# A change to a kernel

A Trainium2 kernel in raw Bass. Each change is traced through the code before it is run; then its result is given, and at the end why.

## The inputs

From the reference program:

~~~python
D_MODEL = 1024
BATCH = 1
SEQ = 512
DEPTH = 2
N_EVEN = (DEPTH + 1) // 2
N_ODD = DEPTH // 2
S5_WIDTH = D_MODEL // 2
S5_GROUP = 16
S5_GROUPS = S5_WIDTH // S5_GROUP
S5_STATE = 64
S5_DT_MIN = 1e-3
S5_DT_MAX = 1e-1
CONV_WIDTH = D_MODEL // 2
CONV_K = 31
MIX_IN = S5_WIDTH + 2 * CONV_WIDTH
MIX_WIDTH = S5_WIDTH + CONV_WIDTH
HEAD_DIM = 64
N_Q_HEADS = D_MODEL // HEAD_DIM
N_KV_HEADS = 2
Q_PER_KV = N_Q_HEADS // N_KV_HEADS
QKV_WIDTH = (N_Q_HEADS + 2 * N_KV_HEADS) * HEAD_DIM
WINDOW = 128
ROPE_THETA = 500000.0
ROPE_DIM = HEAD_DIM // 4
PEER_HEADS = 8
PEER_N_KEYS = 128
PEER_N_EXPERTS = PEER_N_KEYS * PEER_N_KEYS
PEER_QUERY_DIM = 256
PEER_HALF = PEER_QUERY_DIM // 2
PEER_TOPK = 16
PEER_TOKEN_BLOCK = 128
NORM_EPS = 1e-6
kernel_name = "hybrid_s5_conv_swa_peer"
~~~

The reference program's inputs, by name, type and shape:

~~~text
x: float32 [1, 512, 1024]
norm_mix: float32 [2, 1024]
norm_ffn: float32 [2, 1024]
norm_final: float32 [1024]
mix_w_in: float32 [1, 1024, 1536]
s5_lambda_re: float32 [1, 32, 64]
s5_lambda_im: float32 [1, 32, 64]
s5_log_step: float32 [1, 32]
s5_b_re: float32 [1, 32, 64, 16]
s5_b_im: float32 [1, 32, 64, 16]
s5_c_re: float32 [1, 32, 16, 64]
s5_c_im: float32 [1, 32, 16, 64]
s5_d: float32 [1, 32, 16]
s5_w_glu: float32 [1, 512, 512]
conv_dw_w: float32 [1, 31, 512]
conv_dw_b: float32 [1, 512]
conv_ln_g: float32 [1, 512]
conv_ln_b: float32 [1, 512]
mix_w_out: float32 [1, 1024, 1024]
attn_w_qkv: float32 [1, 1024, 1280]
attn_b_qkv: float32 [1, 1280]
attn_sinks: float32 [1, 16]
attn_w_o: float32 [1, 1024, 1024]
peer_w_q: float32 [2, 1024, 2048]
peer_sub_keys: float32 [2, 8, 2, 128, 128]
peer_u: float32 [2, 16384, 1024]
peer_v: float32 [2, 16384, 1024]
~~~

## The kernel

This version passes the check below. Parts that the changes do not touch are left out, as marked.

~~~python
import concourse.bass as bass
from concourse import mybir
from concourse.alu_op_type import AluOpType
from contextlib import ExitStack
import math
import numpy as np
P = 128
F32 = mybir.dt.float32
I32 = mybir.dt.int32
U32 = mybir.dt.uint32
F32R = mybir.dt.float32r
ALU = AluOpType
ACT = mybir.ActivationFunctionType
AX_X = mybir.AxisListType.X
SEQ, DM = 512, 1024
NB = SEQ // P
KD = DM // P
EPS = 1e-6
S5_W, S5_G, S5_H, S5_P = 512, 32, 16, 64
NST = S5_G * S5_P // P
UT = S5_W // P
CONV_K = 31
NH, NKV, HD, ROT = 16, 2, 64, 8
QKV = (NH + 2 * NKV) * HD
NEG = -1.0e30
PH, PK, TOPK = 8, 128, 16
NEXP = PK * PK
NQT = 2 * PH
class Chain:
    def __init__(self, eng, sem):
        self.eng, self.sem, self.n = eng, sem, 0
    def link(self, ins):
        self.n += 1
        ins.then_inc(self.sem, 1)
        self.eng.wait_ge(self.sem, self.n)
class Sems:
    def __init__(self, nc, ctx, tag):
        self.nc, self.ctx, self.tag, self.made = nc, ctx, tag, []
    def __call__(self, name):
        s = self.nc.alloc_semaphore(self.tag + name)
        self.made.append(s)
        return s
    def block(self):
        self.ctx.callback(self.clear)
        return self.ctx.enter_context(self.nc.Block())
    def clear(self):
        self.nc.clear_and_free_semaphores(self.made)
        self.nc.all_engine_barrier()
def bc(ap, shape):
    return ap.broadcast_to(shape)
class Norm:
    def __init__(self, sem, tag, x, h, hT, stat, g, tp, ident):
        self.x, self.h, self.hT, self.stat, self.g, self.tp, self.ident = x, h, hT, stat, g, tp, ident
        self.squares, self.mean_ready = sem(tag + "_squares"), sem(tag + "_mean_ready")
        self.root, self.rstd_ready = sem(tag + "_root"), sem(tag + "_rstd_ready")
        self.g_loaded, self.h_ready = sem(tag + "_g_loaded"), sem(tag + "_h_ready")
        self.turned, self.hT_ready = sem(tag + "_turned"), sem(tag + "_hT_ready")
    def act_sums(self, act, b, x_ready, value):
        act.wait_ge(x_ready, value)
        act.activation(self.h[:, b, :], self.x[:, b, :], ACT.Square,
                       accum_out=self.stat[:, 0, b:b + 1]).then_inc(self.squares, 1)
        act.wait_ge(self.mean_ready, b + 1)
        act.activation(self.stat[:, 2, b:b + 1], self.stat[:, 1, b:b + 1], ACT.Sqrt).then_inc(self.root, 1)
    def dve_scale(self, dve, b):
        dve.wait_ge(self.squares, b + 1)
        dve.tensor_scalar(self.stat[:, 1, b:b + 1], self.stat[:, 0, b:b + 1], 1.0 / DM, EPS, ALU.mult, ALU.add)\
           .then_inc(self.mean_ready, 1)
        dve.wait_ge(self.root, b + 1)
        dve.reciprocal(self.stat[:, 3, b:b + 1], self.stat[:, 2, b:b + 1]).then_inc(self.rstd_ready, 1)
        dve.wait_ge(self.rstd_ready, b + 1)
        if b == 0:
            dve.wait_ge(self.g_loaded, 16)
        dve.scalar_tensor_tensor(self.h[:, b, :], self.x[:, b, :], self.stat[:, 3, b:b + 1], self.g,
                                 ALU.mult, ALU.mult).then_inc(self.h_ready, 1)
    def pe_turn(self, pe, b):
        pe.wait_ge(self.h_ready, b + 1)
        for n in (2 * b, 2 * b + 1):
            if n >= 2:
                pe.wait_ge(self.hT_ready, n - 1)
            for q in range(4):
                k = 4 * (n % 2) + q
                mm = pe.transpose(self.tp[n % 2][:, q, :], self.h[:, b, k * P:(k + 1) * P], self.ident)
            mm.then_inc(self.turned, 1)
    def act_take(self, act, b):
        for n in (2 * b, 2 * b + 1):
            act.wait_ge(self.turned, n + 1)
            half = n % 2
            act.copy(self.hT[:, 4 * half:4 * half + 4, b * P:(b + 1) * P], self.tp[half]).then_inc(self.hT_ready, 1)
    def act_all(self, act, x_ready, values):
        for b in range(NB):
            self.act_sums(act, b, x_ready, values[b])
            if b:
                self.act_take(act, b - 1)
        self.act_take(act, NB - 1)
def hybrid_mixer(nc, D, x, h, hT, low, stat, ident, loaded, iota):
    with ExitStack() as ctx:
        def sb(name, shape, dt=F32):
            return ctx.enter_context(nc.sbuf_tensor(name, shape, dt))
        sem = Sems(nc, ctx, "m0_")
        late = h[:, :, :].rearrange("p b (two t) -> p (b two) t", two=2)
        yg, cv = late[:, 0:4, :], late[:, 4:8, :]
        PAD = CONV_K - 1
        vpad_lo, diag_lo = low
        wring = sb("m0_wring", [P, 4, 1024])
        uT = sb("m0_uT", [P, UT, SEQ])
        vpad = [sb("m0_vpad", [P, UT, PAD + SEQ], F32R), vpad_lo]
        gsg = sb("m0_gsg", [P, 2, SEQ])
        g = gsg[:, :, :].rearrange("p a t -> p (a t)")
        ec = sb("m0_ec", [P, NST, SEQ])
        w_out = ec[:, :, :].rearrange("p (k two) t -> p k (two t)", two=2)
        es = sb("m0_es", [P, NST, SEQ])
        work = sb("m0_work", [P, 16, SEQ])
        tmp_c = work[:, 0:4, :].rearrange("p a t -> p (a t)")
        tmp_s = work[:, 4:8, :].rearrange("p a t -> p (a t)")
        rot = work[:, 0:4, :]
# ... lines 116 to 122 left out
        pv = sb("m0_pv", [P, 40, NST])
# ... lines 124 to 126 left out
        cw_hi, cw_lo = sb("m0_cw_hi", [P, UT, CONV_K], F32R), sb("m0_cw_lo", [P, UT, CONV_K])
        ones = sb("m0_ones", [P, P])
        bank = [ctx.enter_context(nc.psum_tensor(f"m0_ps{i}", [P, SEQ], F32)) for i in range(8)]
        tp = [bank[6][:, :].rearrange("p (a b) -> p a b", a=4), bank[7][:, :].rearrange("p (a b) -> p a b", a=4)]
        s_par = sem("params_loaded")
        s_win = [sem(f"weight_tile{i}_loaded") for i in range(4)]
        s_wuse = sem("weight_tiles_used")
        s_chain = sem("dve_chain")
        s_sin_in = sem("angle_reduced")
        s_sin = sem("sines_ready")
        s_pow = sem("powers_ready")
# ... lines 138 to 141 left out
        s_z = sem("z_tile_done")
        s_zact, s_zdve = sem("z_tile_taken_by_act"), sem("z_tile_taken_by_dve")
# ... lines 144 to 149 left out
        s_vlo, s_cw = sem("conv_input_split"), sem("taps_split")
# ... lines 151 to 161 left out
        s_iota = sem("iota_ready")
        s_x = [sem(f"x{b}_loaded") for b in range(NB)]
        s_wout = sem("w_out_loaded")
        N = Norm(sem, "n", x, h, hT, stat, g, tp, ident[:, :])
        tp2 = [bank[i][:, :].rearrange("p (a b) -> p a b", a=4) for i in range(2)]
        N2 = Norm(sem, "n2", x, h, hT, stat, g, tp2, ident[:, :])
        NZ = 12
        zcol = [0, 1, 2, 3] + [c for i in range(UT) for c in (8 + i, 4 + i)]
# ... lines 170 to 172 left out
        def skip(dve, c):
            dve.wait_ge(s_cmm, 4 * (c + 1))
            dve.scalar_tensor_tensor(yg[:, c, :], uT[:, c, :], dcol[:, 0, c:c + 1], bank[4 + c % 2][:, :],
                                     ALU.mult, ALU.add).then_inc(s_yd, 1)
        @block.sync
        def _(sp_):
            for b in range(NB):
                sp_.dma_start(x[:, b, :], D["x"][b * P:(b + 1) * P, :]).then_inc(s_x[b], 16)
            sp_.dma_start(ident[:, :], D["ident"]).then_inc(loaded, 16)
            sp_.dma_start(g, D["g_mix"][0:1, :].to_broadcast([P, DM])).then_inc(N.g_loaded, 16)
            for dst, src in ((sp[:, :, :], D["s5_scal"]), (bT[:, :, :, :], D["s5_bT"]), (cT[:, :, :, :], D["s5_cT"]),
                             (dcol[:, :, :], D["chan_cols"]), (cw[:, :, :], D["conv_w"])):
                sp_.dma_start(dst, src).then_inc(s_par, 16)
            for n in range(NZ + 2):
                if n >= 4:
                    sp_.wait_ge(s_wuse, n - 3)
                slot = wring[:, n % 4, :]
                if n < NZ:
                    dst, src = slot.rearrange("p (k c) -> p k c", k=KD), win[zcol[n]]
                else:
                    dst, src = slot.rearrange("p (k c) -> p k c", k=2), wglu[:, 2 * (n - NZ):2 * (n - NZ) + 2, :]
                sp_.dma_start(dst, src).then_inc(s_win[n % 4], 16)
            sp_.wait_ge(s_pd, 2 * NST)
            sp_.dma_start(w_out, D["w_out"].rearrange("(k p) c -> p k c", p=P)).then_inc(s_wout, 16)
            sp_.wait_ge(s_sout, UT)
            sp_.dma_start(g, D["g_ffn"][0:1, :].to_broadcast([P, DM])).then_inc(N2.g_loaded, 16)
        @block.gpsimd
        def _(pool):
# ... lines 201 to 206 left out
            pool.wait_ge(s_cw, 1)
            pool.tensor_tensor(cw_lo[:, :, :], cw[:, :, :], cw_hi[:, :, :], ALU.subtract).then_inc(s_cw, 1)
            pool.wait_ge(s_cw, 2)
            ch = Chain(pool, s_poolc)
# ... lines 211 to 227 left out
            def make_diag(upto):
                nonlocal done
                for q in range(done, upto):
                    if q >= 8:
                        pool.wait_ge(s_tap, q - 7)
                    for part, c in ((0, cw_hi), (1, cw_lo)):
                        pool.tensor_scalar(diag[part][:, q % 8, :], ident[:, :],
                                           c[:, q // CONV_K, q % CONV_K:q % CONV_K + 1], 1.0,
                                           ALU.mult, ALU.mult).then_inc(s_diag, 1)
                done = upto
            pool.wait_ge(s_z, NZ)
            for part in range(2):
                pool.tensor_scalar(vpad[part][:, :, 0:PAD], bc(ident[:, 0:PAD].unsqueeze(1), [P, UT, PAD]), 0.0, 1.0,
# ... lines 241 to 249 left out
        def _(act):
            for b in range(NB):
                N.act_sums(act, b, s_x[b], 16)
                if b:
                    N.act_take(act, b - 1)
            N.act_take(act, NB - 1)
            act.wait_ge(s_sin_in, 1)
            act.activation(pv[:, 20, :], pv[:, 15, :], ACT.Sin).then_inc(s_sin, 1)
            act.activation(pv[:, 21, :], pv[:, 15, :], ACT.Sin, scale=0.5).then_inc(s_sin, 1)
            for n in range(UT):
                act.wait_ge(s_z, n + 1)
                act.copy(uT[:, n, :], bank[n % 4][:, :]).then_inc(s_zact, 1)
            for i in range(UT):
                act.wait_ge(s_z, 4 + 2 * i + 1)
                if i >= 2:
                    act.wait_ge(s_zdve, i - 1)
                act.activation(gsg[:, i % 2, :], bank[(4 + 2 * i) % 4][:, :], ACT.Sigmoid).then_inc(s_zact, 1)
            for i in range(UT):
                act.wait_ge(s_tap, CONV_K * (i + 1))
                act.activation(cv[:, i, :], bank[6][:, :], ACT.Identity, bias=dcol[:, 1, i:i + 1]).then_inc(s_cv, 1)
                act.wait_ge(s_yd, i + 1)
                act.activation(yg[:, i, :], yg[:, i, :], ACT.Gelu).then_inc(s_yg, 1)
            for i in range(UT):
                act.wait_ge(s_cen, i + 1)
                act.activation(rot[:, i, :], cv[:, i, :], ACT.Square).then_inc(s_sq, 1)
            for i in range(UT):
                act.wait_ge(s_glu, i + 1)
                if i >= 2:
                    act.wait_ge(s_sout, i - 1)
                act.activation(gsg[:, i % 2, :], bank[i % 4][:, :], ACT.Sigmoid).then_inc(s_gs, 1)
            act.wait_ge(s_vr, 1)
            act.activation(st[:, 0, 0, :], st[:, 0, 1, :], ACT.Sqrt).then_inc(s_sd, 1)
            for i in range(UT):
                act.wait_ge(s_yn, i + 1)
                act.activation(hT[:, 4 + i, :], cv[:, i, :], ACT.Silu, bias=dcol[:, 3, i:i + 1],
                               scale=dcol[:, 2, i:i + 1]).then_inc(s_lnout, 1)
            N2.act_all(act, s_xr, [2, 4, 6, 8])
        @block.vector
        def _(dve):
            ch = Chain(dve, s_chain)
            def V(i):
                return pv[:, i, :]
            def ts(o, a, s1, s2, op0, op1=ALU.bypass):
                ch.link(dve.tensor_scalar(o, a, s1, s2, op0, op1))
            def tt(o, a, b, op):
                ch.link(dve.tensor_tensor(o, a, b, op))
            def stt(o, a, s, b, op0, op1):
                ch.link(dve.scalar_tensor_tensor(o, a, s, b, op0, op1))
            MAGIC = 12582912.0
            def exp_small(o, a, n, r, t):
                ts(t, a, -87.0, 88.0, ALU.max, ALU.min)
                ts(n, t, 1.0 / math.log(2.0), MAGIC, ALU.mult, ALU.add)
                ts(n, n, MAGIC, None, ALU.subtract)
                stt(r, n, -0.693359375, t, ALU.mult, ALU.add)
                stt(r, n, 2.12194440e-4, r, ALU.mult, ALU.add)
                ts(t, r, 1.0 / math.factorial(8), None, ALU.mult)
                for q in range(7, 0, -1):
                    stt(t, t, 1.0 / math.factorial(q), r, ALU.add, ALU.mult)
                ts(t, t, 1.0, None, ALU.add)
                ts(n.bitcast(I32), n, 127.0, 8388608.0, ALU.add, ALU.mult)
                tt(o, t, n, ALU.mult)
            for b in range(NB):
                N.dve_scale(dve, b)
            dve.wait_ge(s_par, 80)
            lre, lim = sp[:, 0, :], sp[:, 1, :]
            exp_small(V(0), sp[:, 2, :], V(1), V(2), V(3))
            tt(V(4), lre, V(0), ALU.mult)
# ... lines 317 to 324 left out
            stt(V(13), V(11), -c2, V(12), ALU.mult, ALU.add)
            stt(V(14), V(11), -c3, V(13), ALU.mult, ALU.add)
            dve.tensor_scalar(V(15), V(14), 3.1415925, -3.1415925, ALU.min, ALU.max).then_inc(s_sin_in, 1)
            dve.wait_ge(s_sin, 2)
            stt(V(22), V(21), -2.0, V(21), ALU.mult, ALU.mult)
            ts(pw[:, 0, 0, :], V(22), 1.0, None, ALU.add)
            ts(pw[:, 1, 0, :], V(20), 1.0, None, ALU.mult)
            for j in range(8):
                tt(V(23), pw[:, 0, j, :], pw[:, 0, j, :], ALU.mult)
                tt(V(24), pw[:, 1, j, :], pw[:, 1, j, :], ALU.mult)
                tt(pw[:, 0, j + 1, :], V(23), V(24), ALU.subtract)
                stt(pw[:, 1, j + 1, :], pw[:, 0, j, :], 2.0, pw[:, 1, j, :], ALU.mult, ALU.mult)
            dve.memset(ec[:, :, 0:1], 1.0).then_inc(s_first, 1)
            dve.memset(es[:, :, 0:1], 0.0).then_inc(s_first, 1)
            dve.sem_inc(s_pow, 1)
            dve.wait_ge(s_first, 2)
            for j in range(9):
                n = 1 << j
                for a, m in ([(0, n)] if n <= 128 else [(o, 128) for o in range(0, n, 128)]):
# ... lines 344 to 349 left out
                    ch.n += 2
                    dve.wait_ge(s_chain, ch.n)
                    tt(ec[:, :, n + a:n + a + m], ec[:, :, n + a:n + a + m], t, ALU.subtract)
                dve.sem_inc(s_ec, 1)
            ts(V(25), V(5), -1.0, None, ALU.add)
            tt(V(26), V(5), V(22), ALU.mult)
            tt(V(27), V(25), V(26), ALU.add)
            tt(V(28), V(5), V(20), ALU.mult)
# ... lines 358 to 375 left out
            tt(cc[:, 2, :, :], cT[:, 1, :, :], kr, ALU.mult)
            stt(cc[:, 2, :, :], cc[:, 2, :, :], -1.0, cc[:, 1, :, :], ALU.mult, ALU.subtract)
            dve.sem_inc(s_coef, 1)
            for i in range(UT):
                dve.wait_ge(s_zact, UT + i + 1)
                dve.wait_ge(s_z, 4 + 2 * i + 2)
                dve.tensor_tensor(cv[:, i, :], bank[(5 + 2 * i) % 4][:, :], gsg[:, i % 2, :], ALU.mult)\
                   .then_inc(s_zdve, 1)
                dve.wait_ge(s_zdve, i + 1)
                dve.tensor_copy(vpad[0][:, i, PAD:], cv[:, i, :]).then_inc(s_vlo, 1)
            dve.wait_ge(s_vlo, UT)
            for i in range(UT):
                dve.tensor_tensor(vpad[1][:, i, PAD:], cv[:, i, :], vpad[0][:, i, PAD:], ALU.subtract)\
                   .then_inc(s_vlo, 1)
            def states(k):
                dve.wait_ge(s_pd, 2 * (k + 1))
                dve.wait_ge(s_pp, 2 * (k + 1))
                for o, a, op in ((0, 3, ALU.subtract), (2, 1, ALU.add)):
                    dve.tensor_tensor(pr[:, k % 2, o, :], pr[:, k % 2, o, :], pr[:, k % 2, a, :], op).then_inc(s_h, 1)
            dve.wait_ge(s_es, 9)
            for k in range(NST):
                mag = bc(pv[:, 5, k:k + 1], [P, SEQ])
                vre, vim = bank[2 * (k % 2)], bank[2 * (k % 2) + 1]
                dve.wait_ge(s_v, k + 1)
                dve.tensor_tensor(rot[:, 0, :], vre[:, :], ec[:, k, :], ALU.mult).then_inc(s_chain, 1)
                dve.tensor_tensor(rot[:, 1, :], vim[:, :], es[:, k, :], ALU.mult).then_inc(s_chain, 1)
                dve.tensor_tensor(rot[:, 2, :], vim[:, :], ec[:, k, :], ALU.mult).then_inc(s_chain, 1)
                dve.tensor_tensor(rot[:, 3, :], vre[:, :], es[:, k, :], ALU.mult).then_inc(s_chain, 1)
                dve.wait_ge(s_chain, ch.n + 2)
                dve.tensor_tensor(rot[:, 0, :], rot[:, 0, :], rot[:, 1, :], ALU.add).then_inc(s_chain, 1)
                dve.wait_ge(s_chain, ch.n + 4)
                dve.tensor_tensor(rot[:, 2, :], rot[:, 2, :], rot[:, 3, :], ALU.subtract).then_inc(s_chain, 1)
                dve.sem_inc(s_vused, 1)
                dve.wait_ge(s_chain, ch.n + 5)
                if k >= 2:
                    dve.wait_ge(s_pp, 2 * (k - 1))
                dve.tensor_tensor_scan(st[:, k % 2, 0, :], mag, rot[:, 0, :], 0.0, ALU.mult, ALU.add).then_inc(s_state, 1)
                dve.wait_ge(s_chain, ch.n + 6)
                dve.tensor_tensor_scan(st[:, k % 2, 1, :], mag, rot[:, 2, :], 0.0, ALU.mult, ALU.add).then_inc(s_state, 1)
                ch.n += 6
                if k >= 2:
# ... lines 417 to 428 left out
            for i in range(UT):
                dve.tensor_tensor(cv[:, i, :], cv[:, i, :], bank[6][:, :], ALU.subtract).then_inc(s_cen, 1)
            for i in range(UT):
                dve.wait_ge(s_gs, i + 1)
                dve.tensor_tensor(hT[:, i, :], yg[:, i, :], gsg[:, i % 2, :], ALU.mult).then_inc(s_sout, 1)
            dve.wait_ge(s_var, 1)
            dve.tensor_scalar(st[:, 0, 1, :], bank[7][:, :], EPS, None, ALU.add).then_inc(s_vr, 1)
# ... lines 436 to 438 left out
            for i in range(UT):
                dve.tensor_tensor(cv[:, i, :], cv[:, i, :], st[:, 1, 0, :], ALU.mult).then_inc(s_yn, 1)
            for n in range(2 * NB):
                dve.wait_ge(s_o, n + 1)
# ... lines 443 to 448 left out
        def _(pe):
            pe.wait_ge(loaded, 16)
            for b in range(NB):
                N.pe_turn(pe, b)
            pe.wait_ge(N.hT_ready, 2 * NB)
            for n in range(NZ):
                pe.wait_ge(s_win[n % 4], 16 * (n // 4 + 1))
                if n >= 4:
                    m = n - 4
                    if m < 4:
                        pe.wait_ge(s_zact, m + 1)
                    elif m % 2 == 0:
                        pe.wait_ge(s_zact, 4 + (m - 4) // 2 + 1)
                    else:
                        pe.wait_ge(s_zdve, (m - 5) // 2 + 1)
                w = wring[:, n % 4, :].rearrange("p (k c) -> p k c", k=KD)
                for k in range(KD):
                    mm = pe.matmul(bank[n % 4][:, :], w[:, k, :], hT[:, k, :], start=(k == 0), stop=(k == KD - 1))
                mm.then_inc(s_z, 1)
                pe.wait_ge(s_z, n + 1)
                pe.sem_inc(s_wuse, 1)
            def inputs(k):
                if k == 0:
                    pe.wait_ge(s_zact, 2 * UT)
                    pe.wait_ge(s_zdve, UT)
                if k >= 2:
                    pe.wait_ge(s_vused, k - 1)
                c, r = k // 4, 32 * (k % 4)
                for part in range(2):
                    mm = pe.matmul(bank[2 * (k % 2) + part][:, :], bT[r:r + 32, part, c, :], uT[r:r + 32, c, :],
                                   start=True, stop=True, tile_position=(r, 0))
                mm.then_inc(s_v, 1)
            def outputs(k):
                c, r = k // 4, 32 * (k % 4)
                if k == 0:
                    pe.wait_ge(s_coef, 1)
                if k % 4 == 0 and c >= 2:
                    pe.wait_ge(s_yd, c - 1)
                pe.wait_ge(s_h, 2 * (k + 1))
                for part in range(2):
                    mm = pe.matmul(bank[4 + c % 2][r:r + 32, :], cc[:, 2 * part, k, :], pr[:, k % 2, 2 * part, :],
                                   start=(part == 0), stop=(part == 1), tile_position=(0, r))
                mm.then_inc(s_cmm, 1)
# ... lines 492 to 495 left out
            for k in range(NST):
                if k + 1 < NST:
                    inputs(k + 1)
                while taps < min(8 * (k + 1), UT * CONV_K):
# ... lines 500 to 502 left out
                    if j == 0:
                        pe.wait_ge(s_vlo, UT + i + 1)
                    pe.wait_ge(s_diag, 2 * (taps + 1))
                    for w, v in ((0, 0), (1, 0), (0, 1)):
# ... lines 507 to 519 left out
            for q in range(2):
                pe.wait_ge(s_win[(NZ + q) % 4], 16 * ((NZ + q) // 4 + 1))
            for i in range(UT):
                for k in range(UT):
# ... lines 524 to 530 left out
            def project(o, ks):
                b, half = o // 2, o % 2
                for k in ks:
                    mm = pe.matmul(bank[o][:, :], hT[:, k, b * P:(b + 1) * P], w_out[:, k, half * 512:(half + 1) * 512],
                                   start=(k == 0), stop=(k == KD - 1))
                if k == KD - 1:
                    mm.then_inc(s_o, 1)
# ... lines 538 to 556 left out
def peer(nc, D, layer, x, h, hT, stat, ident, iota, g_next, out=None):
    tag = f"p{layer}_"
    R = 8
    with ExitStack() as ctx:
        def sb(name, shape, dt=F32):
            return ctx.enter_context(nc.sbuf_tensor(tag + name, shape, dt))
        def two(name, shape, dt=F32):
            return [sb(f"{name}{p}", shape, dt) for p in range(2)]
        sem = Sems(nc, ctx, tag)
# ... lines 566 to 568 left out
        S = sb("S", [P, NB, 2, PK])
# ... lines 570 to 582 left out
        bankA = ctx.enter_context(nc.psum_tensor(tag + "psA", [P, SEQ], F32))
        bankB = ctx.enter_context(nc.psum_tensor(tag + "psB", [P, SEQ], F32))
        hp = ctx.enter_context(nc.psum_tensor(tag + "hp", [P, DM], F32))
        acc = [ctx.enter_context(nc.psum_tensor(f"{tag}acc{p}", [P, DM], F32)) for p in range(2)]
        tp = [bankA[:, :].rearrange("p (a b) -> p a b", a=4), bankB[:, :].rearrange("p (a b) -> p a b", a=4)]
# ... lines 588 to 606 left out
        N = Norm(sem, "n", x, h, hT, stat, g[:, :], tp, ident[:, :])
        PIECES = (slice(0, P), slice(P, SEQ))
# ... lines 609 to 612 left out
        def held(eng, name, s, value):
            eng.wait_ge(s, value)
            eng.sem_inc(s_tick[name], 1)
# ... lines 616 to 618 left out
            def load(n, c, row):
                sp.dma_start(wq[c][:, :, :].rearrange("p k c -> p (k c)"), wq_d[row, :]).then_inc(s_wq[c], 16)
                sp.dma_start(keys[c][:, :], keys_d[row, :]).then_inc(s_keys[c], 16)
# ... lines 622 to 635 left out
            def rows(p, k, slots, free, landed, ids, table, value):
                held(pool, "pool", free, value)
                pool.indirect_dma_start(slots[:, k % R, :], None, table,
                                        bass.IndirectOffsetOnAxis(ap=ids[p][:, k:k + 1], axis=0))\
                    .then_inc(landed[k % R], 16)
            def step(v, b, more):
                p = b % 2
                if more:
                    held(pool, "pool", s_idu, v + 2)
                held(pool, "pool", s_idv, v + 1)
                for k in range(TOPK):
                    if more:
                        rows(1 - p, k, urow, s_ufree, s_ug, idu, utab, 16 * v + 16 + k + 1)
                    rows(p, k, vrow, s_vfree, s_vg, idv, vtab, 16 * v + k + 1)
# ... lines 650 to 658 left out
        def _(act):
            def stage_h(v, b):
                held(act, "act", s_ufree, 16 * v + R)
                act.copy(hp[:, :], h[:, b, :]).then_inc(s_h, 1)
            def exponents(v, p):
                held(act, "act", s_best, v + 1)
                act.activation(e[p][:, :], best[p][:, :], ACT.Exp, bias=negm[p][:, 0:1],
                               accum_out=esum[p][:, 0:1]).then_inc(s_exp, 1)
            def take_queries(t, c):
                held(act, "act", s_q, t + 1)
                act.copy(qT[c][:, :], bankA[:, :]).then_inc(s_qT, 1)
            def weights(v, p):
                held(act, "act", s_ufree, 16 * v + 16 + R)
                act.activation(ga[p][:, :], a[p][:, :], ACT.Gelu).then_inc(s_gelu, 1)
                held(act, "act", s_dgfree, v + 1)
                held(act, "act", s_w, v + 1)
                for k in range(TOPK):
                    act.activation(diag[p][:, k, :], ident[:, :], ACT.Copy, scale=w[p][:, k:k + 1]).then_inc(s_dg, 1)
            def step(hd, b, last):
                v, p = 4 * hd + b, b % 2
                if not (last and b == NB - 1):
                    stage_h(v + 1, (b + 1) % NB)
                if not (last and b >= NB - 2):
                    exponents(v + 2, p)
                if b < 2 and not last:
                    take_queries(2 * hd + 2 + b, b)
                if not (last and b == NB - 1):
                    weights(v + 1, 1 - p)
            for n, cols in enumerate(PIECES):
                for c in range(2):
                    act.wait_ge(s_q0, 2 * n + c + 1)
                    act.copy(qT[c][:, cols], acc[0][:, c * SEQ:(c + 1) * SEQ][:, cols]).then_inc(s_qT0, 1)
            stage_h(0, 0)
            exponents(0, 0)
# ... lines 693 to 707 left out
            def both(f):
                for c in range(2):
                    f(c).then_inc(s_chain, 1)
                ch.n += 2
                dve.wait_ge(s_chain, ch.n)
            def take_scores(head):
                held(dve, "dve", s_sd, 2 * head + 2)
                for c, bank in enumerate((bankB, bankA)):
                    dve.tensor_copy(S[:, :, c, :], bank[:, :].rearrange("p (b k) -> p b k", b=NB)).then_inc(s_S, 1)
                held(dve, "dve", s_S, 2 * head + 2)
# ... lines 718 to 748 left out
            def v_indices(p):
                ch.link(dve.tensor_copy(idv[p][:, :], idu[p][:, :]))
                dve.sem_inc(s_idv, 1)
            def dots(v, p):
                held(dve, "dve", s_h, v + 1)
                for k in range(TOPK):
                    dve.wait_ge(s_ug[k % R], 32 * v + 16 * (k // R + 1))
                    dve.tensor_tensor_reduce(urow[:, k % R, :], urow[:, k % R, :], hp[:, :], 1.0, 0.0,
                                             ALU.mult, ALU.add, a[p][:, k:k + 1]).then_inc(s_ufree, 1)
                held(dve, "dve", s_exp, v + 1)
                ch.link(dve.reciprocal(rs[p][:, :], esum[p][:, :]))
                held(dve, "dve", s_gelu, v + 1)
                ch.link(dve.scalar_tensor_tensor(w[p][:, :], ga[p][:, :], rs[p][:, 0:1], e[p][:, :],
                                                 ALU.mult, ALU.mult))
                dve.sem_inc(s_w, 1)
# ... lines 764 to 783 left out
            def take_first(n, blocks):
                for c, bank in enumerate((bankB, bankA)):
                    dve.wait_ge(s_sd0, 2 * n + c + 1)
                    dve.tensor_copy(S[:, blocks, c, :],
                                    bank[:, :].rearrange("p (b k) -> p b k", b=NB)[:, blocks, :]).then_inc(s_S0, 1)
                dve.wait_ge(s_S0, 2 * n + 2)
# ... lines 790 to 803 left out
            def queries(head, c):
                pe.wait_ge(s_wq[c], 16 * (head + 1))
                if c == 1:
                    pe.wait_ge(s_qT, 2 * head + 1)
                else:
                    pe.wait_ge(s_S, 2 * head)
                for k in range(KD):
                    mm = pe.matmul(bankA[:, :], wq[c][:, k, :], hT[:, k, :], start=(k == 0), stop=(k == KD - 1))
                mm.then_inc(s_q, 1)
            def scores(head, c):
                pe.wait_ge(s_keys[c], 16 * (head + 1))
                pe.wait_ge(s_qT, 2 * head + c + 1)
                for b in range(NB):
                    mm = pe.matmul((bankB, bankA)[c][:, b * PK:(b + 1) * PK], qT[c][:, b * P:(b + 1) * P],
                                   keys[c][:, :], start=True, stop=True, skip_group_check=True)
                mm.then_inc(s_sd, 1)
            def release(head, c):
                pe.wait_ge(s_sd, 2 * head + c + 1)
                pe.sem_inc(s_wqfree, 1)
# ... lines 823 to 878 left out
def attention_mixer(nc, D, x, h, hT, stat, ident):
    QUADS = NB * NH // 4
    SLOT = (0, 2, 1, 3)
    with ExitStack() as ctx:
        def sb(name, shape, dt=F32):
            return ctx.enter_context(nc.sbuf_tensor("at_" + name, shape, dt))
        sem = Sems(nc, ctx, "at_")
# ... lines 886 to 901 left out
        bank = [ctx.enter_context(nc.psum_tensor(f"at_ps{i}", [P, 2, 512], F32)) for i in range(4)]
        def B(i):
            return bank[i // 2][:, i % 2, :]
        tp = [B(0).rearrange("p (a b) -> p a b", a=4), B(1).rearrange("p (a b) -> p a b", a=4)]
# ... lines 906 to 917 left out
        N = Norm(sem, "n", x, h, hT, stat, g[:, :], tp, ident[:, :])
        PIECES = [(0, 512), (512, 512), (1024, 256)]
        BESIDE = {0: ("qkv", 6), 1: ("qkv", 7), 2: ("qkv", 8), 4: ("qkv", 9), 5: ("qkv", 10), 6: ("qkv", 11),
                  7: ("out", 0), 8: ("out", 1), 9: ("out", 2), 10: ("out", 3), 13: ("out", 4), 14: ("out", 5)}
        AHEAD = 2 * len(PIECES)
        def piece_bank(m):
            return B(m % 4 if m < AHEAD else 7)
        def out_bank(o):
            return B(6 if o == 2 * NB - 1 else 7)
        block = sem.block()
        @block.sync
        def _(sp):
            w_d = D["w_qkv"].rearrange("(k p) c -> p k c", p=P)
            for q, (c0, cn) in enumerate(PIECES):
                for k in (0, KD // 2):
                    sp.dma_start(wqkv[:, k:k + KD // 2, c0:c0 + cn], w_d[:, k:k + KD // 2, c0:c0 + cn])\
                      .then_inc(s_w[2 * q + 2 * k // KD], 16)
            sp.dma_start(bias[:, :], D["b_qkv"].to_broadcast([P, QKV])).then_inc(s_c, 16)
            sp.dma_start(cs[:, :, :, :], D["rope"]).then_inc(s_c, 16)
            sp.dma_start(sinks[:, :], D["sinks"].to_broadcast([P, NH])).then_inc(s_c, 16)
            sp.dma_start(mask[:, :, :], D["masks"]).then_inc(s_c, 16)
            sp.dma_start(wo[:, :, :], D["w_o"].rearrange("(k p) c -> p k c", p=P)).then_inc(s_wo, 16)
            sp.dma_start(g[:, :], D["g_ffn"][1:2, :].to_broadcast([P, DM])).then_inc(N.g_loaded, 16)
        @block.gpsimd
        def _(pool):
            pool.memset(kT[:, :, 0:P], 0.0).then_inc(s_pad, 1)
            pool.memset(v[:, 0, :], 0.0).then_inc(s_pad, 1)
        @block.scalar
        def _(act):
            def take_qk(b):
                for q in range(2):
                    act.wait_ge(s_tq, 3 * b + q + 1)
                    act.copy(qT[:, b, 4 * q:4 * q + 4, :].rearrange("p a t -> p (a t)"), B(4 + q)).then_inc(s_tqt, 1)
                act.wait_ge(s_tq, 3 * b + 3)
                act.copy(kT[:, :, P + b * P:P + (b + 1) * P],
                         B(7)[:, 0:2 * P].rearrange("p (g t) -> p g t", g=2)).then_inc(s_tqt, 1)
            def exps(n):
                act.wait_ge(s_nm, n + 1)
                if n >= 2:
                    act.wait_ge(s_tpd, n - 1)
                for j in range(4):
                    act.activation(pe_[:, n % 2, j, :], sc[:, n % 2, j, :], ACT.Exp, bias=sm[:, n % 2, 2, j:j + 1],
                                   accum_out=sm[:, n % 2, 5, j:j + 1]).then_inc(s_e, 1)
                act.activation(sm[:, n % 2, 4, :], sm[:, n % 2, 3, :], ACT.Exp).then_inc(s_e, 1)
            def take_turned(n):
                act.wait_ge(s_tpd, n + 1)
                if n >= 2:
                    act.wait_ge(s_pv, n - 1)
                act.copy(pT[:, n % 2, :, :].rearrange("p (a c) t -> p a (c t)", a=2), bank[2][:, :, :]).then_inc(s_tpt, 1)
            def take_outputs(n):
                act.wait_ge(s_pv, n + 1)
                b, quad = n // 4, n % 4
                act.copy(hT[:, 2 * quad:2 * quad + 2, b * P:(b + 1) * P],
                         B(6)[:, 0:2 * P].rearrange("p (m t) -> p m t", m=2)).then_inc(s_pvt, 1)
# ... lines 972 to 990 left out
        def _(dve):
# ... lines 992 to 1008 left out
            def rotate(b):
# ... lines 1010 to 1017 left out
                dve.wait_ge(s_chain, ch.n)
                dve.tensor_tensor(x1, rt[:, 0, :, :], rt[:, 1, :, :], ALU.subtract).then_inc(s_chain, 1)
                dve.tensor_tensor(x2, rt[:, 2, :, :], rt[:, 3, :, :], ALU.add).then_inc(s_chain, 1)
                ch.n += 2
                dve.wait_ge(s_chain, ch.n)
                dve.tensor_copy(kd[:, b, :, :, :], bc(qk[:, b, NH:, :].unsqueeze(2), [P, NKV, 2, HD])).then_inc(s_rope, 1)
            def add_out(o):
                dve.wait_ge(s_o, o + 1)
                b, half = o // 2, o % 2
                xs = x[:, b, half * 512:(half + 1) * 512]
                dve.tensor_tensor(xs, xs, out_bank(o), ALU.add).then_inc(s_xr, 1)
                if half == 1:
                    N.dve_scale(dve, b)
# ... lines 1031 to 1045 left out
            def back(n):
                dve.wait_ge(s_e, 5 * (n + 1))
                c = sm[:, n % 2, :, :]
                ch.link(dve.tensor_tensor(c[:, 6, :], c[:, 5, :], c[:, 4, :], ALU.add))
                ch.link(dve.reciprocal(c[:, 7, :], c[:, 6, :]))
                dve.tensor_tensor(pe_[:, n % 2, :, :], pe_[:, n % 2, :, :],
                                  bc(c[:, 7, :].unsqueeze(2), [P, 4, 2 * P]), ALU.mult).then_inc(s_pn, 1)
# ... lines 1053 to 1067 left out
        def _(pe):
            def project(m):
                b, q = m // len(PIECES), m % len(PIECES)
                c0, cn = PIECES[q]
                if 4 <= m < AHEAD:
                    pe.wait_ge(s_pt, m - 3)
                for k in range(KD):
                    if b == 0 and k % (KD // 2) == 0:
                        pe.wait_ge(s_w[2 * q + 2 * k // KD], 16)
                    mm = pe.matmul(piece_bank(m)[:, 0:cn], hT[:, k, b * P:(b + 1) * P], wqkv[:, k, c0:c0 + cn],
                                   start=(k == 0), stop=(k == KD - 1))
                mm.then_inc(s_p, 1)
            def project_out(o):
                b, half = o // 2, o % 2
                pe.wait_ge(s_pvt, 4 * (b + 1))
                pe.wait_ge(s_wo, 16)
                for k in range(KD):
                    mm = pe.matmul(out_bank(o), hT[:, k, b * P:(b + 1) * P], wo[:, k, half * 512:(half + 1) * 512],
                                   start=(k == 0), stop=(k == KD - 1))
                mm.then_inc(s_o, 1)
            def bank7_free(n):
                past = [BESIDE[i] for i in BESIDE if i < n]
                if past:
                    kind, i = past[-1]
                    pe.wait_ge(s_pt if kind == "qkv" else s_xr, i + 1)
# ... lines 1093 to 1122 left out
            def turn_probs(n):
                pe.wait_ge(s_pn, n + 1)
                if n:
                    pe.wait_ge(s_tpt, n)
                if n % 4 == 2 and n // 4 + 1 < NB:
                    pe.wait_ge(s_tqt, 3 * (n // 4 + 2))
                for t in range(8):
                    mm = pe.transpose(bank[2][:, t // 4, (t % 4) * P:(t % 4 + 1) * P],
                                      pe_[:, n % 2, t // 2, (t % 2) * P:(t % 2 + 1) * P], ident[:, :])
                mm.then_inc(s_tpd, 1)
# ... lines 1133 to 1177 left out
def build(nc, D, out):
    with ExitStack() as ctx:
        x = ctx.enter_context(nc.sbuf_tensor("x_res", [P, NB, DM], F32))
        ident = ctx.enter_context(nc.sbuf_tensor("ident", [P, P], F32))
        loaded = ctx.enter_context(nc.semaphore("ident_loaded"))
        iota = ctx.enter_context(nc.sbuf_tensor("iota16", [P, TOPK], F32))
        stat = ctx.enter_context(nc.sbuf_tensor("norm_stat", [P, 4, NB], F32))
        h = ctx.enter_context(nc.sbuf_tensor("h", [P, NB, DM], F32))
        with nc.sbuf_tensor("m0_vpad_lo", [P, UT, CONV_K - 1 + SEQ], F32R) as vpad_lo, \
                nc.sbuf_tensor("m0_diag_lo", [P, 8, P], F32R) as diag_lo:
            low = (vpad_lo, diag_lo)
        hT = ctx.enter_context(nc.sbuf_tensor("hT", [P, KD, SEQ], F32))
        hybrid_mixer(nc, D, x, h, hT, low, stat, ident, loaded, iota)
        peer(nc, D, 0, x, h, hT, stat, ident, iota, D["g_mix"][1:2, :])
        attention_mixer(nc, D, x, h, hT, stat, ident)
        peer(nc, D, 1, x, h, hT, stat, ident, iota, D["g_fin"], out)
def kernel(**inputs):
# ... lines 1195 to 1198 left out
    def tiles(v, n):
        return v.reshape(n, P).T
# ... lines 1201 to 1206 left out
    for part, (bn, cn) in enumerate((("s5_b_re", "s5_c_re"), ("s5_b_im", "s5_c_im"))):
# ... lines 1208 to 1224 left out
    D = {"w_qkv": a["attn_w_qkv"][0], "b_qkv": a["attn_b_qkv"], "sinks": a["attn_sinks"].reshape(NH // 4, 2, 2).transpose(0, 2, 1).reshape(1, NH), "w_o": a["attn_w_o"][0],
# ... lines 1226 to 1232 left out
    for name, v in D.items():
        v = np.ascontiguousarray(v)
        arrays[f"in_{name}"] = v
        aps[name] = nc.dram_tensor(f"in_{name}", v.shape, mybir.dt.from_np(v.dtype), kind="ExternalInput").ap()
    out = nc.dram_tensor("out", (SEQ, DM), F32, kind="ExternalOutput").ap()
# ... lines 1238 to 1241 left out
~~~

## The check

Each version is built for the chip and then run in the instruction-level simulator with its race detector on. The run must end, and the outputs must be finite and agree with the reference within bounds. A version can fail by a data race, a semaphore race, a deadlock, NaN or inf, wrong values, a read of memory that it has not written, or a refusal by the build. The simulator fills memory that was never written with NaN and refuses most reads of bytes that still belong to an earlier tile.

## Change 1, to the kernel above

~~~diff
--- before.py
+++ after.py
@@ -55,6 +55,7 @@
         self.root, self.rstd_ready = sem(tag + "_root"), sem(tag + "_rstd_ready")
         self.g_loaded, self.h_ready = sem(tag + "_g_loaded"), sem(tag + "_h_ready")
         self.turned, self.hT_ready = sem(tag + "_turned"), sem(tag + "_hT_ready")
+        self.emptied = self.hT_ready
     def act_sums(self, act, b, x_ready, value):
         act.wait_ge(x_ready, value)
         act.activation(self.h[:, b, :], self.x[:, b, :], ACT.Square,
@@ -75,17 +76,19 @@
     def pe_turn(self, pe, b):
         pe.wait_ge(self.h_ready, b + 1)
         for n in (2 * b, 2 * b + 1):
-            if n >= 2:
-                pe.wait_ge(self.hT_ready, n - 1)
+            banks = len(self.tp)
+            if n >= banks:
+                pe.wait_ge(self.emptied, n - banks + 1)
             for q in range(4):
                 k = 4 * (n % 2) + q
-                mm = pe.transpose(self.tp[n % 2][:, q, :], self.h[:, b, k * P:(k + 1) * P], self.ident)
+                mm = pe.transpose(self.tp[n % banks][:, q, :], self.h[:, b, k * P:(k + 1) * P], self.ident)
             mm.then_inc(self.turned, 1)
     def act_take(self, act, b):
         for n in (2 * b, 2 * b + 1):
             act.wait_ge(self.turned, n + 1)
             half = n % 2
-            act.copy(self.hT[:, 4 * half:4 * half + 4, b * P:(b + 1) * P], self.tp[half]).then_inc(self.hT_ready, 1)
+            act.copy(self.hT[:, 4 * half:4 * half + 4, b * P:(b + 1) * P],
+                     self.tp[n % len(self.tp)]).then_inc(self.hT_ready, 1)
     def act_all(self, act, x_ready, values):
         for b in range(NB):
             self.act_sums(act, b, x_ready, values[b])
@@ -100,7 +103,7 @@
         late = h[:, :, :].rearrange("p b (two t) -> p (b two) t", two=2)
         yg, cv = late[:, 0:4, :], late[:, 4:8, :]
         PAD = CONV_K - 1
-        vpad_lo, diag_lo = low
+        hT_hi, hT_lo, vpad_lo, diag_lo = low
         wring = sb("m0_wring", [P, 4, 1024])
         uT = sb("m0_uT", [P, UT, SEQ])
         vpad = [sb("m0_vpad", [P, UT, PAD + SEQ], F32R), vpad_lo]
@@ -109,6 +112,9 @@
         ec = sb("m0_ec", [P, NST, SEQ])
         w_out = ec[:, :, :].rearrange("p (k two) t -> p k (two t)", two=2)
         es = sb("m0_es", [P, NST, SEQ])
+        with nc.sbuf_tensor("m0_below_w", [P, 8 * SEQ], F32), \
+                nc.sbuf_tensor("m0_w_split", [P, 2, 2, 1024], F32R) as w_split:
+            pass
         work = sb("m0_work", [P, 16, SEQ])
         tmp_c = work[:, 0:4, :].rearrange("p a t -> p (a t)")
         tmp_s = work[:, 4:8, :].rearrange("p a t -> p (a t)")
@@ -127,10 +133,11 @@
         cw_hi, cw_lo = sb("m0_cw_hi", [P, UT, CONV_K], F32R), sb("m0_cw_lo", [P, UT, CONV_K])
         ones = sb("m0_ones", [P, P])
         bank = [ctx.enter_context(nc.psum_tensor(f"m0_ps{i}", [P, SEQ], F32)) for i in range(8)]
-        tp = [bank[6][:, :].rearrange("p (a b) -> p a b", a=4), bank[7][:, :].rearrange("p (a b) -> p a b", a=4)]
+        tp = [bank[i][:, :].rearrange("p (a b) -> p a b", a=4) for i in range(4, 8)]
         s_par = sem("params_loaded")
         s_win = [sem(f"weight_tile{i}_loaded") for i in range(4)]
-        s_wuse = sem("weight_tiles_used")
+        s_whi, s_wlo = sem("w_high_parts_ready"), sem("w_low_parts_ready")
+        s_hlo = sem("hT_low_parts_ready")
         s_chain = sem("dve_chain")
         s_sin_in = sem("angle_reduced")
         s_sin = sem("sines_ready")
@@ -162,7 +169,8 @@
         s_iota = sem("iota_ready")
         s_x = [sem(f"x{b}_loaded") for b in range(NB)]
         s_wout = sem("w_out_loaded")
-        N = Norm(sem, "n", x, h, hT, stat, g, tp, ident[:, :])
+        N = Norm(sem, "n", x, h, hT_hi, stat, g, tp, ident[:, :])
+        N.emptied = s_hlo
         tp2 = [bank[i][:, :].rearrange("p (a b) -> p a b", a=4) for i in range(2)]
         N2 = Norm(sem, "n2", x, h, hT, stat, g, tp2, ident[:, :])
         NZ = 12
@@ -185,7 +193,7 @@
                 sp_.dma_start(dst, src).then_inc(s_par, 16)
             for n in range(NZ + 2):
                 if n >= 4:
-                    sp_.wait_ge(s_wuse, n - 3)
+                    sp_.wait_ge(s_wlo, n - 3)
                 slot = wring[:, n % 4, :]
                 if n < NZ:
                     dst, src = slot.rearrange("p (k c) -> p k c", k=KD), win[zcol[n]]
@@ -253,17 +261,26 @@
                 if b:
                     N.act_take(act, b - 1)
             N.act_take(act, NB - 1)
-            act.wait_ge(s_sin_in, 1)
-            act.activation(pv[:, 20, :], pv[:, 15, :], ACT.Sin).then_inc(s_sin, 1)
-            act.activation(pv[:, 21, :], pv[:, 15, :], ACT.Sin, scale=0.5).then_inc(s_sin, 1)
-            for n in range(UT):
+            def high(n):
+                act.wait_ge(s_win[n % 4], 16 * (n // 4 + 1))
+                act.copy(w_split[:, n % 2, 0, :], wring[:, n % 4, :]).then_inc(s_whi, 1)
+            high(0)
+            high(1)
+            for n in range(NZ):
                 act.wait_ge(s_z, n + 1)
-                act.copy(uT[:, n, :], bank[n % 4][:, :]).then_inc(s_zact, 1)
-            for i in range(UT):
-                act.wait_ge(s_z, 4 + 2 * i + 1)
-                if i >= 2:
-                    act.wait_ge(s_zdve, i - 1)
-                act.activation(gsg[:, i % 2, :], bank[(4 + 2 * i) % 4][:, :], ACT.Sigmoid).then_inc(s_zact, 1)
+                if n + 2 < NZ:
+                    high(n + 2)
+                if n < UT:
+                    act.copy(uT[:, n, :], bank[n % 4][:, :]).then_inc(s_zact, 1)
+                elif n % 2 == 0:
+                    i = (n - UT) // 2
+                    if i >= 2:
+                        act.wait_ge(s_zdve, i - 1)
+                    act.activation(gsg[:, i % 2, :], bank[n % 4][:, :], ACT.Sigmoid).then_inc(s_zact, 1)
+                if n == 1:
+                    act.wait_ge(s_sin_in, 1)
+                    act.activation(pv[:, 20, :], pv[:, 15, :], ACT.Sin).then_inc(s_sin, 1)
+                    act.activation(pv[:, 21, :], pv[:, 15, :], ACT.Sin, scale=0.5).then_inc(s_sin, 1)
             for i in range(UT):
                 act.wait_ge(s_tap, CONV_K * (i + 1))
                 act.activation(cv[:, i, :], bank[6][:, :], ACT.Identity, bias=dcol[:, 1, i:i + 1]).then_inc(s_cv, 1)
@@ -308,8 +325,31 @@
                 ts(t, t, 1.0, None, ALU.add)
                 ts(n.bitcast(I32), n, 127.0, 8388608.0, ALU.add, ALU.mult)
                 tt(o, t, n, ALU.mult)
+            def low_h(n):
+                b, half = n // 2, n % 2
+                dve.wait_ge(N.hT_ready, n + 1)
+                dve.tensor_tensor(hT_lo[:, b, 4 * half:4 * half + 4, :], tp[n % 4],
+                                  hT_hi[:, 4 * half:4 * half + 4, b * P:(b + 1) * P], ALU.subtract).then_inc(s_hlo, 1)
+            def low_w(n):
+                dve.wait_ge(s_whi, n + 1)
+                dve.tensor_tensor(w_split[:, n % 2, 1, :], wring[:, n % 4, :], w_split[:, n % 2, 0, :],
+                                  ALU.subtract).then_inc(s_wlo, 1)
+            def gate(i):
+                dve.wait_ge(s_zact, UT + i + 1)
+                dve.wait_ge(s_z, 4 + 2 * i + 2)
+                dve.tensor_tensor(rot[:, i, :], bank[(5 + 2 * i) % 4][:, :], gsg[:, i % 2, :], ALU.mult)\
+                   .then_inc(s_zdve, 1)
+                dve.wait_ge(s_zdve, i + 1)
+                dve.tensor_copy(vpad[0][:, i, PAD:], rot[:, i, :]).then_inc(s_vlo, 1)
             for b in range(NB):
                 N.dve_scale(dve, b)
+                if b:
+                    low_h(2 * b - 2)
+                    low_h(2 * b - 1)
+            low_h(2 * NB - 2)
+            low_h(2 * NB - 1)
+            low_w(0)
+            low_w(1)
             dve.wait_ge(s_par, 80)
             lre, lim = sp[:, 0, :], sp[:, 1, :]
             exp_small(V(0), sp[:, 2, :], V(1), V(2), V(3))
@@ -325,6 +365,8 @@
             stt(V(13), V(11), -c2, V(12), ALU.mult, ALU.add)
             stt(V(14), V(11), -c3, V(13), ALU.mult, ALU.add)
             dve.tensor_scalar(V(15), V(14), 3.1415925, -3.1415925, ALU.min, ALU.max).then_inc(s_sin_in, 1)
+            low_w(2)
+            low_w(3)
             dve.wait_ge(s_sin, 2)
             stt(V(22), V(21), -2.0, V(21), ALU.mult, ALU.mult)
             ts(pw[:, 0, 0, :], V(22), 1.0, None, ALU.add)
@@ -334,6 +376,7 @@
                 tt(V(24), pw[:, 1, j, :], pw[:, 1, j, :], ALU.mult)
                 tt(pw[:, 0, j + 1, :], V(23), V(24), ALU.subtract)
                 stt(pw[:, 1, j + 1, :], pw[:, 0, j, :], 2.0, pw[:, 1, j, :], ALU.mult, ALU.mult)
+            low_w(4)
             dve.memset(ec[:, :, 0:1], 1.0).then_inc(s_first, 1)
             dve.memset(es[:, :, 0:1], 0.0).then_inc(s_first, 1)
             dve.sem_inc(s_pow, 1)
@@ -350,7 +393,13 @@
                     ch.n += 2
                     dve.wait_ge(s_chain, ch.n)
                     tt(ec[:, :, n + a:n + a + m], ec[:, :, n + a:n + a + m], t, ALU.subtract)
+                    if n >= 32 and (n, a) != (256, 128):
+                        low_w(n.bit_length() - 1)
                 dve.sem_inc(s_ec, 1)
+            gate(0)
+            low_w(9)
+            gate(1)
+            low_w(10)
             ts(V(25), V(5), -1.0, None, ALU.add)
             tt(V(26), V(5), V(22), ALU.mult)
             tt(V(27), V(25), V(26), ALU.add)
@@ -376,22 +425,19 @@
             tt(cc[:, 2, :, :], cT[:, 1, :, :], kr, ALU.mult)
             stt(cc[:, 2, :, :], cc[:, 2, :, :], -1.0, cc[:, 1, :, :], ALU.mult, ALU.subtract)
             dve.sem_inc(s_coef, 1)
-            for i in range(UT):
-                dve.wait_ge(s_zact, UT + i + 1)
-                dve.wait_ge(s_z, 4 + 2 * i + 2)
-                dve.tensor_tensor(cv[:, i, :], bank[(5 + 2 * i) % 4][:, :], gsg[:, i % 2, :], ALU.mult)\
-                   .then_inc(s_zdve, 1)
-                dve.wait_ge(s_zdve, i + 1)
-                dve.tensor_copy(vpad[0][:, i, PAD:], cv[:, i, :]).then_inc(s_vlo, 1)
+            low_w(11)
+            gate(2)
+            gate(3)
             dve.wait_ge(s_vlo, UT)
             for i in range(UT):
-                dve.tensor_tensor(vpad[1][:, i, PAD:], cv[:, i, :], vpad[0][:, i, PAD:], ALU.subtract)\
+                dve.tensor_tensor(vpad[1][:, i, PAD:], rot[:, i, :], vpad[0][:, i, PAD:], ALU.subtract)\
                    .then_inc(s_vlo, 1)
             def states(k):
                 dve.wait_ge(s_pd, 2 * (k + 1))
                 dve.wait_ge(s_pp, 2 * (k + 1))
                 for o, a, op in ((0, 3, ALU.subtract), (2, 1, ALU.add)):
                     dve.tensor_tensor(pr[:, k % 2, o, :], pr[:, k % 2, o, :], pr[:, k % 2, a, :], op).then_inc(s_h, 1)
+            dve.wait_ge(s_vlo, 2 * UT)
             dve.wait_ge(s_es, 9)
             for k in range(NST):
                 mag = bc(pv[:, 5, k:k + 1], [P, SEQ])
@@ -450,9 +496,9 @@
             pe.wait_ge(loaded, 16)
             for b in range(NB):
                 N.pe_turn(pe, b)
-            pe.wait_ge(N.hT_ready, 2 * NB)
+            pe.wait_ge(s_hlo, 2 * NB)
             for n in range(NZ):
-                pe.wait_ge(s_win[n % 4], 16 * (n // 4 + 1))
+                pe.wait_ge(s_wlo, n + 1)
                 if n >= 4:
                     m = n - 4
                     if m < 4:
@@ -461,12 +507,13 @@
                         pe.wait_ge(s_zact, 4 + (m - 4) // 2 + 1)
                     else:
                         pe.wait_ge(s_zdve, (m - 5) // 2 + 1)
-                w = wring[:, n % 4, :].rearrange("p (k c) -> p k c", k=KD)
+                w = [w_split[:, n % 2, part, :].rearrange("p (k c) -> p k c", k=KD) for part in range(2)]
+                hs = [hT_hi, hT_lo[:, :, :, :].rearrange("p b k t -> p k b t")]
                 for k in range(KD):
-                    mm = pe.matmul(bank[n % 4][:, :], w[:, k, :], hT[:, k, :], start=(k == 0), stop=(k == KD - 1))
+                    for wp, hpart in ((0, 0), (1, 0), (0, 1)):
+                        mm = pe.matmul(bank[n % 4][:, :], w[wp][:, k, :], hs[hpart][:, k],
+                                       start=(k == 0 and (wp, hpart) == (0, 0)), stop=(k == KD - 1 and hpart == 1))
                 mm.then_inc(s_z, 1)
-                pe.wait_ge(s_z, n + 1)
-                pe.sem_inc(s_wuse, 1)
             def inputs(k):
                 if k == 0:
                     pe.wait_ge(s_zact, 2 * UT)
@@ -1182,10 +1229,14 @@
         loaded = ctx.enter_context(nc.semaphore("ident_loaded"))
         iota = ctx.enter_context(nc.sbuf_tensor("iota16", [P, TOPK], F32))
         stat = ctx.enter_context(nc.sbuf_tensor("norm_stat", [P, 4, NB], F32))
+        with nc.sbuf_tensor("m0_hT_lo", [P, NB, KD, P], F32R) as hT_lo:
+            pass
         h = ctx.enter_context(nc.sbuf_tensor("h", [P, NB, DM], F32))
+        with nc.sbuf_tensor("m0_hT_hi", [P, KD, SEQ], F32R) as hT_hi:
+            pass
         with nc.sbuf_tensor("m0_vpad_lo", [P, UT, CONV_K - 1 + SEQ], F32R) as vpad_lo, \
                 nc.sbuf_tensor("m0_diag_lo", [P, 8, P], F32R) as diag_lo:
-            low = (vpad_lo, diag_lo)
+            low = (hT_hi, hT_lo, vpad_lo, diag_lo)
         hT = ctx.enter_context(nc.sbuf_tensor("hT", [P, KD, SEQ], F32))
         hybrid_mixer(nc, D, x, h, hT, low, stat, ident, loaded, iota)
         peer(nc, D, 0, x, h, hT, stat, ident, iota, D["g_mix"][1:2, :])
~~~

### Trace

1. Hunks in order.
- `Norm.emptied` defaults to `hT_ready`; `pe_turn` and `act_take` index `n % len(self.tp)`.
- `low` carries `hT_hi` and `hT_lo`; `w_split` is allocated and released just before `work`.
- `tp` becomes banks 4-7; `s_wuse` goes; `s_whi`, `s_wlo`, `s_hlo` come.
- N writes `hT_hi`, with `N.emptied = s_hlo`; the sync ring waits on `s_wlo`.
- ACT: `high(n)`, one loop over 12 z tiles, and the sines move to `n == 1`.
- DVE: `low_h`, `low_w`, and `gate` into `rot` instead of `cv`; an extra `s_vlo` wait of 8.
- PE: three matmuls per k on split operands.
- `build`: `hT_lo` is released before `h`, `hT_hi` before `vpad_lo`/`diag_lo`/`hT`.

2. Places. `hT_lo` is 4*8*128*4 = 16384 bytes, the size of `h`, released immediately before `h`: the same bytes. `hT_hi` is 16384 bytes and lies under `vpad_lo` (8672), `diag_lo` (4096) and later `hT`. `m0_below_w` is 16 KiB, so `w_split` (16 KiB) lies on `work[8:16]`. `tmp_c` and `rot` are `work[0:4]`, `tmp_s` is `work[4:8]`. No peak grows.

3. Does `low_h` overwrite `h` before it is transposed? For n = 3, it writes `hT_lo[:, 1, 4:8, :]`, which is `h[:, 1, 512:1024]`. Transposes n = 3 read k = 4..7 of block 1, exactly those bytes. The order is `turned` 4, ACT copy, `hT_ready` 4, then `low_h(3)`. The other half of the block is untouched, so the overlay is exact.

4. Banks. Turn n = 4 writes bank 4 again and waits `s_hlo` >= 1, after the DVE read, which itself follows the ACT read through `hT_ready`. Turn 7 waits 4. No two engines meet in a bank. N2 has two banks: n = 2 waits `hT_ready` 1, as before. DVE reaches `low_h(0)` after `dve_scale(1)`, which needs only `act_sums(1)`; ACT runs that before `act_take(0)`. No cycle there. z begins at `s_hlo` 8.

5. Operand check of `low_h`: `tp` is [P,4,128] in PSUM, `hT_hi` slice [P,4,128] in SBUF, output [P,4,128]. One tensor input is in PSUM, as the Trainium skill's PSUM page requires of VectorE. F32R outputs come from an ACT copy and a DVE subtraction; the kernel already makes `vpad` this way.

6. Weight ring. `high(n)` waits `s_win`, `low_w(n)` waits `s_whi` n+1, PE waits `s_wlo` n+1. Load 4 into slot 0 waits `s_wlo` 1; both readers of tile 0 have finished, since `low_w(0)` follows `high(0)`. Load 13 waits 10, and `low_w(9)` is the last reader of slot 1. `high(2)` rewrites `w_split` slot 0 after `s_z` 1, which fires on the last matmul of tile 0; the tensor engine page says matmuls complete in program order. The removed PE self-wait fed only the removed semaphore.

7. Does each tile get exactly one `low_w`? Calls are 0, 1, 2, 3, 4; in the doubling, n = 32 gives 5, 64 gives 6, 128 gives 7, and 256 has offsets 0 and 128, of which only offset 0 gives 8. Then 9, 10 and 11. Twelve, in order, so `s_wlo` values match tile numbers.

8. Could the interleaving deadlock?
- Start: `low_w(0)`, `low_w(1)` need the first two highs. z tiles 0 and 1 run; ACT issues `high(2)`, `high(3)`, then waits `s_sin_in`. DVE posts that before `low_w(2)` and `low_w(3)`, and both highs precede the sine wait. `s_sin` 2 then arrives.
- Middle: `low_w(4)` needs `high(4)`, after `s_z` 3, which needs `s_wlo` 3. `low_w(8)` needs `high(8)`, after `s_z` 7; PE tile 6 waits `s_zact` 3 and `s_wlo` 7, both available. `gate(0)` needs `s_zact` 5 (ACT n = 4) and `s_z` 6. `low_w(9)` needs `high(9)` at ACT n = 7, after `s_z` 8. `gate(1)` needs `s_zact` 6 and `s_z` 8.
- End: `low_w(10)` needs `s_z` 9; tile 8 waits `s_zact` 5. ACT n = 8 waits `s_zdve` 1, and PE tile 9 waits the same. `low_w(11)` needs `high(11)` after `s_z` 10. Tile 10 waits `s_zact` 6 and tile 11 `s_zdve` 2, both given. ACT n = 10 waits `s_zdve` 2. `gate(2)` needs `s_zact` 7, `s_z` 10; `gate(3)` needs `s_zact` 8, `s_z` 12. All reachable.

9. Is `rot` free at `gate(0)`? The last printed doubling write is a linked `tt`, so DVE has waited on its reads of `t`. Which temporary `t` is, the Pool's share of the doubling, and the coefficient lines between `gate(1)` and `gate(2)` are left out; nothing printed conflicts. Later `rot[:, 0, :]` is rewritten only after `dve.wait_ge(s_vlo, 2 * UT)`, when all four low subtractions have read it. Within `gate`, the `s_zdve` wait orders the copy after the product.

10. Ends of lifetimes. `hT_hi` is read until `s_z` 12. DVE writes `vpad[1]` after `gate(3)`, which waits `s_z` 12; the Pool pad writes follow `pool.wait_ge(s_z, NZ)`. Calls to `make_diag` are left out. `cv` and `yg` over `hT_lo` are written after `s_tap` and `s_cmm`, raised by PE matmuls behind z. DVE writes the scans `st` after `s_v`, also behind z. The views of `work[8:16]` are defined in left-out lines.

11. Matmul shape and value. `hT_lo` rearranged gives [P,4,128] for one k, with 512 columns in order b, t, matching column b*128+t of `hT_hi[:, k]`. Output is [P,512], one bank. Partition is dim 0 and the inner run is contiguous. The count agrees; whether the builder wants equal ranks is not printed. `start` is set on (k=0, hi·hi) only, `stop` on k=7 with `hpart` 1, the last of 24. hi·hi + lo·hi + hi·lo drops only lo·lo, so the precision should remain close to fp32.

12. Later users. `inputs(0)` waits `s_zact` 8 and `s_zdve` 4, and both totals are reached. Output bank 4 is reused after `s_hlo` 8. wglu tiles still wait `s_win` 64. `hT` is now first written late by DVE and ACT, and before that only z read it in the printed lines.

13. Forecast: a pass. The riskiest new access is `low_h` writing over `h`, closed by `dve.wait_ge(N.hT_ready, n + 1)`; next is `rot` as the gate buffer, closed by the `s_vlo` wait of 8. Residual doubt lies in the left-out views of `work` and the two-dimensional moving operand.

Verdict before the run: it passes the check (chance of passing: 82 in 100).

### Result

The version passed the check.

## Why change 1 passed

A near version failed with a data race:

~~~text
PsumBankConflict: PSUM bank conflict (core 0): PE WRITE(m0_ps6) and the earlier DVE READ(m0_ps6) both use PSUM bank 6, partitions 0-31, and nothing orders them: the earlier instruction is DVE instruction #7 and engine PE is only synchronized with DVE instructions through #6.
Prior Instruction I-786 : DVE TensorTensor wait:S[m0_n_hT_ready]>=1 out=[dt.float32r@m0_hT_lo_set:[[4096, 128], [1, 512]]] in=[dt.float32@m0_ps6_set:[[512, 128], [1, 512]], dt.float32r@m0_hT_hi_set:[[4096, 128], [512, 4], [1, 128]]] op=AluOpType.subtract  update:S[m0_hT_low_parts_ready]++1
[cut]
~~~

From that version to this one (the hunks that bear on the fault; 2 others are left out):

~~~diff
--- before.py
+++ after.py
@@ -56,4 +56,5 @@
         self.g_loaded, self.h_ready = sem(tag + "_g_loaded"), sem(tag + "_h_ready")
         self.turned, self.hT_ready = sem(tag + "_turned"), sem(tag + "_hT_ready")
+        self.emptied = self.hT_ready
     def act_sums(self, act, b, x_ready, value):
         act.wait_ge(x_ready, value)
@@ -76,9 +77,10 @@
         pe.wait_ge(self.h_ready, b + 1)
         for n in (2 * b, 2 * b + 1):
-            if n >= 2:
-                pe.wait_ge(self.hT_ready, n - 1)
+            banks = len(self.tp)
+            if n >= banks:
+                pe.wait_ge(self.emptied, n - banks + 1)
             for q in range(4):
                 k = 4 * (n % 2) + q
-                mm = pe.transpose(self.tp[n % 2][:, q, :], self.h[:, b, k * P:(k + 1) * P], self.ident)
+                mm = pe.transpose(self.tp[n % banks][:, q, :], self.h[:, b, k * P:(k + 1) * P], self.ident)
             mm.then_inc(self.turned, 1)
     def act_take(self, act, b):
@@ -131,5 +134,5 @@
         ones = sb("m0_ones", [P, P])
         bank = [ctx.enter_context(nc.psum_tensor(f"m0_ps{i}", [P, SEQ], F32)) for i in range(8)]
-        tp = [bank[6][:, :].rearrange("p (a b) -> p a b", a=4), bank[7][:, :].rearrange("p (a b) -> p a b", a=4)]
+        tp = [bank[i][:, :].rearrange("p (a b) -> p a b", a=4) for i in range(4, 8)]
         s_par = sem("params_loaded")
         s_win = [sem(f"weight_tile{i}_loaded") for i in range(4)]
@@ -168,4 +171,5 @@
         s_wout = sem("w_out_loaded")
         N = Norm(sem, "n", x, h, hT_hi, stat, g, tp, ident[:, :])
+        N.emptied = s_hlo
         tp2 = [bank[i][:, :].rearrange("p (a b) -> p a b", a=4) for i in range(2)]
         N2 = Norm(sem, "n2", x, h, hT, stat, g, tp2, ident[:, :])
~~~

The easiest place to break is bank reuse in `pe_turn`. Each turned bank now has two readers: ACT's copy into `hT_hi`, then DVE's `low_h`, which waits `N.hT_ready` and subtracts. A semaphore raised by the first reader cannot release the bank.

The near version kept two banks and `pe.wait_ge(self.hT_ready, n - 1)`. At n = 2, PE rewrote `m0_ps6` once ACT had copied, at `hT_ready` 1. That same value starts `low_h(0)`, which the message names: I-786, a DVE TensorTensor waiting `S[m0_n_hT_ready]>=1` and reading `m0_ps6`. PE was synchronized with DVE only through #6; the read is #7.

Here `N.emptied = s_hlo`, raised by `low_h` itself, and `pe.wait_ge(self.emptied, n - banks + 1)` makes n = 4 wait 1 and n = 7 wait 4 before banks 4 and 7 are written again. Four banks mean only turns 4 to 7 wait on it. Four banks with the old semaphore would lean on `h_ready` instead: turns 4 and 5 wait for 3 and turns 6 and 7 for 4, and `dve_scale` raises those values after the matching `low_h` in DVE's program order (not run).

The rule comes from the message, and the Trainium skill's PSUM page says the same: two engines on one bank and quadrant need an order. For N2, `emptied` stays `hT_ready`, where ACT is the only printed reader.

On a chip. No chip run of this version is shown, and a pass in the simulator leaves that open.

The trace in hindsight. The forecast was right. Step 4 decided it: turn 4 waits `s_hlo` 1, behind both readers; its counts recompute.

Step 5 is false in "the kernel already makes `vpad` this way": it named an ACT copy, but `vpad[0]` comes from `dve.tensor_copy`, with Pool writing the pad. Step 12 is false in "before that only z read it": z now reads `hT_hi` and `hT_lo`, never `hT`.

Steps 9 and 10 rested partly on left-out lines (temporary `t`, `make_diag` calls, views of `work`). The pass settles step 11's doubt about the two-dimensional moving operand for the builder, and in the simulator those overlays.

To carry over. When a change gives a PSUM bank a second reader on another engine, check that the writer's reuse wait counts the last reader's semaphore; adding banks orders it only where another wait of the writer already stands behind that reader.
